# A change to a kernel

A Trainium2 kernel in Tile. Each change is traced through the code before it is run; then its result is given, and at the end why.

## The inputs

From the reference program:

~~~python
D_MODEL = 1024
BATCH = 1
SEQ = 512
DEPTH = 2
GRID_W = 64
NA_HEADS = 8
NA_HEAD_DIM = 64
NA_WIDTH = NA_HEADS * NA_HEAD_DIM
NA_ROWS = 8
NA_COLS = 16
Q_BLOCK_COLS = 16
KEY_BAND_COLS = Q_BLOCK_COLS + NA_COLS
N_COL_BLOCKS = GRID_W // Q_BLOCK_COLS
F_GROUPS = 4
F_GROUP_DIM = 128
F_WIDTH = F_GROUPS * F_GROUP_DIM
IN_COLS = 3 * NA_WIDTH + F_WIDTH + 2 * D_MODEL
D_FF = 2816
RMS_EPS = 1e-6
kernel_name = "hybrid_na_fnet_macaron_encoder"
_drawn_inputs = setup_inputs
def setup_inputs(seed: int = 0) -> dict:
    key = jax.random.key(seed)
    ks = jax.random.split(key, 20)
    L, D, F = DEPTH, D_MODEL, D_FF
    def w(k, shape, fan_in, mult=1.0):
        return jax.random.normal(k, shape, jnp.float32) * (mult * fan_in ** -0.5)
    def gain(k, shape):
        return 1.0 + 0.05 * jax.random.normal(k, shape, jnp.float32)
    return {
        "x": jax.random.normal(ks[0], (BATCH, SEQ, D), jnp.float32),
        "ffn1_norm": gain(ks[1], (L, D)),
        "ffn1_w_in": w(ks[2], (L, D, 2 * F), D),
        "ffn1_w_out": w(ks[3], (L, F, D), F),
        "mix_norm": gain(ks[4], (L, D)),
        "mix_w_in": w(ks[5], (L, D, IN_COLS), D),
        "mix_gate_bias": 0.1 * jax.random.normal(ks[6], (L, 2, D), jnp.float32),
        "na_rpb": 0.5 * jax.random.normal(ks[7], (L, NA_HEADS, 2 * NA_ROWS - 1, 2 * NA_COLS - 1), jnp.float32),
        "na_w_out": w(ks[8], (L, NA_WIDTH, D), NA_WIDTH),
        "f_w_out": w(ks[9], (L, F_WIDTH, D), F_WIDTH),
        "mix_w_o": w(ks[10], (L, D, D), D),
        "ffn2_norm": gain(ks[11], (L, D)),
        "ffn2_w_in": w(ks[12], (L, D, 2 * F), D),
        "ffn2_w_out": w(ks[13], (L, F, D), F),
        "final_norm": gain(ks[14], (D,)),
    }
def setup_inputs(seed=0):
    import zlib
    import numpy as np
    out = dict(_drawn_inputs(seed))
    spreads = {}
    factors = {'mix_gate_bias': 2.792}
    for name, (base, spread) in spreads.items():
        noise = np.random.default_rng([zlib.crc32(name.encode()), seed]).standard_normal(out[name].shape)
        drawn = base * np.exp(spread * noise) if base else spread * noise
        out[name] = __import__('jax').numpy.asarray(drawn.astype(out[name].dtype))
    for name, factor in factors.items():
        out[name] = (out[name] * factor).astype(out[name].dtype)
    return out
~~~

## The kernel

This version passes the check below. Parts that the changes do not touch are left out, as marked.

~~~python
from contextlib import ExitStack, nullcontext
import numpy as np
import concourse.bass as bass
import concourse.tile as tile
from concourse import mybir
from concourse._compat import with_exitstack
F32 = mybir.dt.float32
F32R = mybir.dt.float32r
BF16 = mybir.dt.bfloat16
I32 = mybir.dt.int32
AF = mybir.ActivationFunctionType
ALU = mybir.AluOpType
AX = mybir.AxisListType
P = 128
D = 1024
T = 512
L = 2
DT = D // P
TB = T // P
FF = 2816
FT = FF // P
ROWS, GW, CB = 8, 64, 8
NH, DH = 8, 64
EPS = 1e-6
NEG = -1.0e30
WARM = 9
AHEAD = 2
ORDER = (1, 5, 2, 6, 7, 3, 4)
FETCH = 8
BAND = (0, 1, 3, 4)
NB = 5
CHUNK = (((0, 1, 10), (2, 3, 4, 5), (6, 7, 8, 9)), ((11, 12, 13), (14, 15, 16, 17), (18, 19, 20, 21)))
PLACE = {f: (h, c, i) for h in range(2) for c in range(3) for i, f in enumerate(CHUNK[h][c])}
def _granules():
    names, at = [], {}
    def put(*key):
        at[key] = len(names)
        names.append(key)
# ... lines 39 to 73 left out
GRAN, GRAN_AT = _granules()
# ... lines 75 to 77 left out
):
    nc = tc.nc
    V, S, G, PE = nc.vector, nc.scalar, nc.gpsimd, nc.tensor
    cp = ctx.enter_context(tc.tile_pool(name="cp", bufs=1))
    sp = ctx.enter_context(tc.tile_pool(name="sp", bufs=1))
    np_ = ctx.enter_context(tc.tile_pool(name="np", bufs=1))
    wp = ctx.enter_context(tc.tile_pool(name="wp", bufs=1))
    kp = ctx.enter_context(tc.tile_pool(name="kp", bufs=1))
    pp = ctx.enter_context(tc.tile_pool(name="pp", bufs=8, space=bass.MemoryType.PSUM))
    dp = ctx.enter_context(tc.tile_pool(name="dp", bufs=2, space=bass.MemoryType.DRAM))
    uid = [0]
    def nm(s):
        uid[0] += 1
        return f"{s}_{uid[0]}"
    def slot(dt=F32, s="k", shape=(4, 256)):
        return kp.tile([P, *shape], dt, tag="k", name=nm(s), bufs=23)
    def hilo(s):
        t = slot(F32R, s, (2, T))
        return t[:, 0, :], t[:, 1, :]
    def bank(s="ps"):
        return pp.tile([P, T], F32, tag="ps", name=nm(s))
    def pair(s="ps"):
        return [bank(s), bank(s)]
    x = cp.tile([P, TB, D], F32, tag="x", name="x")
    gn = cp.tile([P, 6 * DT], F32, tag="gn", name="gn")
    idents = cp.tile([P, 2, P], F32, tag="ident", name="ident")
    ident, mirror = idents[:, 0, :], idents[:, 1, :]
    ones = cp.tile([P, 1], F32, tag="ones", name="ones")
# ... lines 106 to 110 left out
    for _ in range(WARM):
        PE.matmul(pw, warm[:, 0:P], warm, start=True, stop=True)
    class Raw:
        def __init__(self, key, n=1024, plus=None):
            self.key, self.n, self.plus, self.t = key, n, plus, None
        def load(self, parts=1):
            if self.t is None:
                self.t = raw_pool[0](self.n)
                for c in range(0, self.n, self.n // parts):
                    cs = slice(c, c + self.n // parts)
                    nc.sync.dma_start(out=self.t[:, cs], in_=wst[GRAN_AT[self.key]][:, cs])
                if self.plus:
                    G.dma_start(out=self.t, in_=wst[GRAN_AT[self.plus]][:, 0 : self.n], accum_op=ALU.add)
    class Item:
        def __init__(self, raw, add=None, neg=False, stage=0, parts=1, pieces=1, then=None):
            self.raw, self.add, self.neg, self.stage, self.parts = raw, add, neg, stage, parts
            self.pieces, self.then = pieces, then
        def load(self):
            self.raw.load(self.pieces)
            if self.add:
                self.add.load()
        def summed(self):
            if self.add:
                V.tensor_tensor(self.raw.t, self.raw.t, self.add.t, ALU.add)
                self.add = None
        def prep(self, nxt):
            n = self.raw.n
            hi = wp.tile([P, 1024], F32R, tag="whi", name=nm("whi"), bufs=3)[:, 0:n]
            lo = wp.tile([P, 1024], F32R, tag="wlo", name=nm("wlo"), bufs=3)[:, 0:n]
            t = self.raw.t
            self.summed()
            if self.neg:
                S.activation(hi, t, AF.Copy, scale=-1.0)
                self.last = V.scalar_tensor_tensor(lo, t, -1.0, hi.bitcast(F32), ALU.mult, ALU.subtract)
            else:
                for c in range(0, n, n // self.parts):
                    cs = slice(c, c + n // self.parts)
                    S.activation(hi[:, cs], t[:, cs], AF.Copy)
                    if nxt:
                        nxt.summed()
                    self.last = V.tensor_tensor(lo[:, cs], t[:, cs], hi[:, cs].bitcast(F32), ALU.subtract)
            if self.then:
                G.dma_start(out=t, in_=wst[GRAN_AT[self.then]][:, 0:n], accum_op=ALU.add)
            self.out = (hi, lo)
    def stage_items():
        items, st = [], 0
        def add(*a, **k):
            items.append(Item(*a, stage=st, **k))
        def strassen(s, name, idx, sizes, order, dma=False, behind=None):
            def key(q, g):
                return (s, name(q), idx, g) if g < 2 else (s, "h" + q, idx, 0)
            r = {}
            for q, q2 in (("a", None), ("b", None), ("c", "a"), ("d", "c")):
                r[q] = [Raw(key(q, g), n, q2 and key(q2, g)) for g, n in enumerate(sizes)]
            d2 = [Raw(key("d", g), n) for g, n in enumerate(sizes)]
            for m in order:
                for g in range(len(sizes)):
                    a, b, c, d = [r[q][g] for q in "abcd"]
                    if m == 1:
                        add(a, neg=True)
                    elif m == 2:
                        add(b)
                    elif m == 3:
                        add(d, None if dma else b)
                    elif m == 4:
                        add(d2[g])
                    elif m == 5:
                        add(d)
                    elif m == 6:
                        add(d, a, then=b.key if dma else None)
                    else:
                        add(c)
                for key in (behind or {}).get(m, ()):
                    add(Raw(key))
        def out_sizes(c):
            return (1024, 512) if c == 0 else (1024, 1024)
        def ffn(s):
            first = not items
            if first:
                for g in range(4):
                    add(Raw((s, "cl", g)), parts=2 if g < 2 else 1, pieces=2 if g == 0 else 1)
            for j in range(NB):
                order = (1, 2, 5, 6, 7, 3, 4) if first and j == 0 else (1, 5, 6, 2, 7, 3, 4)
                strassen(s, lambda q: q, j, (1024,) * (2 if first or j else 3), order)
            for order in ((1,), (2,), (5, 6, 7, 3), (4,)):
                for c in range(3):
                    strassen(s, lambda q: "o" + q, c, out_sizes(c), order)
        for l in range(L):
            ffn((l, 1))
            st += 1
            s = (l, 0)
            two = (1024, 1024)
            qk = [(s, "qk", g) for g in range(8)]
            strassen(s, lambda q: "u" + q, 0, two, (1, 5, 6, 2, 7, 3, 4), behind={5: qk[0:1], 6: qk[1:2], 2: qk[2:3]})
            for key in qk[3:] + [(s, "f", g) for g in range(4)]:
                add(Raw(key))
            st += 1
            for g in range(2):
                add(Raw((s, "n", 0, g)))
            for i in range(2):
                strassen(s, lambda q: "g" + q, i, two, ORDER, True)
            for g in range(2):
                add(Raw((s, "n", 1, g)))
            strassen(s, lambda q: "w" + q, 0, two, ORDER, True)
            ffn((l, 2))
        return items
    class Stream:
        def __init__(self):
            self.items = stage_items()
            self.pos = self.loaded = self.prepped = 0
            self.stage = 0
        def fetch(self, to):
            n = len(self.items)
            while self.loaded < min(to, n) and self.items[self.loaded].stage <= self.stage:
                self.items[self.loaded].load()
                self.loaded += 1
        def prep(self, to):
            n = len(self.items)
            while self.prepped < min(to, n) and self.items[self.prepped].stage <= self.stage:
                self.fetch(self.prepped + FETCH)
                ahead = self.items[self.prepped + 1 : min(self.prepped + 2, self.loaded)]
                self.items[self.prepped].prep(ahead[0] if ahead else None)
                self.prepped += 1
        def enter(self, stage):
            self.stage = stage
            self.fetch(self.prepped + FETCH)
        def finish_stage(self):
            self.prep(len(self.items))
        def next(self, ahead=AHEAD):
            self.prep(self.pos + 1 + ahead)
            it = self.items[self.pos]
            self.pos += 1
            return it.out
    ws = Stream()
    raw_pool = [None]
    def mm3(ps, lh, ll, rh, rl, start, stop, again=False):
        PE.matmul(ps, lh, rh, start=start, stop=False, skip_group_check=again)
        PE.matmul(ps, lh, rl, start=False, stop=False, skip_group_check=again)
        PE.matmul(ps, ll, rh, start=False, stop=stop, skip_group_check=again)
    def split(hi, lo, src, scale=None):
        if scale is None:
            S.activation(hi, src, AF.Copy)
            V.tensor_tensor(lo, src, hi.bitcast(F32), ALU.subtract)
            return
        S.activation(hi, src, AF.Copy, scale=scale)
        V.scalar_tensor_tensor(lo, src, scale, hi.bitcast(F32), ALU.mult, ALU.subtract)
    def small(s, n=8):
        return sp.tile([P, 8], F32, tag=s, name=nm(s), bufs=2)[:, 0:n]
    def rsqrt(ms, n):
        r, t = small("r", n), small("rt", n)
        V.tensor_single_scalar(t.bitcast(I32), ms.bitcast(I32), 1, ALU.logical_shift_right)
        V.tensor_scalar(r.bitcast(I32), t.bitcast(I32), -1.0, float(0x5F3759DF), ALU.mult, ALU.add)
        for _ in range(3):
            V.tensor_tensor(t, r, r, ALU.mult)
            V.scalar_tensor_tensor(t, t, -0.5, ms, ALU.mult, ALU.mult)
            V.scalar_tensor_tensor(r, t, 1.5, r, ALU.add, ALU.mult)
        return r
    class Norm:
        def __init__(self, idx):
            self.idx = idx
            self.mix = idx % 3 == 1
            self.ssq = small("ssq")
            self.inv = {}
            self.raw = {}
            self.due = []
            self.h = [None, None]
            self.l = [None, None]
        def squares(self, i, j, bs=(0, 1)):
            for tb in [2 * j + b for b in bs]:
                junk = sp.tile([P, T], BF16, tag="junk", name=nm("junk"), bufs=2)
                k = 4 * i + tb
                S.activation(junk, x[:, tb, i * T : (i + 1) * T], AF.Square, accum_out=self.ssq[:, k : k + 1])
        def tiles(self, i):
            if self.h[i] is None:
                self.h[i] = np_.tile([P, 4, T], F32R, tag="xh", name=nm("xh"), bufs=2)
                self.l[i] = np_.tile([P, 4, T], F32R, tag="xl", name=nm("xl"), bufs=2)
        def given(self, i, k, src):
            self.tiles(i)
            g = self.gain(4 * i + k)
            split(self.h[i][:, k, :], self.l[i][:, k, :], src, g)
            for j in range(2):
                if (i, j) not in self.raw:
                    self.raw[i, j] = slot(F32, "xr")
                V.tensor_scalar(self.raw[i, j][:, k, :], src[:, j * 256 : (j + 1) * 256], g, None, ALU.mult)
        def later(self, *quads):
            self.due += quads
        def settle(self):
            while self.due:
                self.quad(*self.due.pop(0))
        def quad(self, i, j):
            self.tiles(i)
            js = slice(j * 256, (j + 1) * 256)
            hq, lq = self.h[i][:, :, js], self.l[i][:, :, js]
            raw = self.raw[i, j] = slot(F32, "xr")
            for k2 in range(2):
                tr = bank("tr").rearrange("p (a b) -> p a b", a=2)
                for k in range(2):
                    d = (4 * i + 2 * k2 + k) * P
                    for b in range(2):
                        PE.transpose(tr[:, k, b * P : (b + 1) * P], x[:, 2 * j + b, d : d + P], ident)
                for k in range(2):
                    kt = 2 * k2 + k
                    S.activation(raw[:, kt, :], tr[:, k, :], AF.Copy, scale=self.gain(4 * i + kt))
            split(hq, lq, raw)
        def gain(self, kt):
            c = self.idx * DT + kt
            return gn[:, c : c + 1]
        def terms(self, tb):
            e, f = small("e", 1), small("ef", 1)
            V.tensor_scalar(e, self.ssq[:, tb : tb + 1], 1.0 / D, EPS, ALU.mult, ALU.add)
            V.tensor_scalar(f, e, -0.5, None, ALU.mult)
            return e, f
        def inverse(self, tb, e, f):
            b = self.ssq[:, 4 + tb : 5 + tb]
            q, mh, r, t = small("sq", 1), small("mh", 1), small("inv", 1), small("rt", 1)
            self.inv[tb] = r
            S.activation(q, b, AF.Sqrt, scale=1.0 / D, bias=e)
            yield
            V.tensor_scalar(mh, b, -0.5 / D, f, ALU.mult, ALU.add)
            V.reciprocal(r, q)
            yield
            V.tensor_scalar(t, r, r, mh, ALU.mult, ALU.mult)
            V.tensor_scalar(r, t, 1.5, r, ALU.add, ALU.mult)
            yield
        def inverses(self, a):
            ms, q, r, t = small("ms", 2), small("sq", 2), small("r", 2), small("rt", 2)
            for b in range(2):
                self.inv[a + b] = r[:, b : b + 1]
            V.tensor_tensor(ms, self.ssq[:, a : a + 2], self.ssq[:, 4 + a : 6 + a], ALU.add)
            yield
            V.tensor_scalar(ms, ms, 1.0 / D, EPS, ALU.mult, ALU.add)
            S.activation(q, ms, AF.Sqrt)
            yield
            V.reciprocal(r, q)
            yield
            V.tensor_tensor(t, r, r, ALU.mult)
            yield
            V.scalar_tensor_tensor(t, t, -0.5, ms, ALU.mult, ALU.mult)
            yield
            V.scalar_tensor_tensor(r, t, 1.5, r, ALU.add, ALU.mult)
            yield
        def rstd(self):
            ms = small("ms", 4)
            with tc.high_priority():
                V.tensor_tensor(ms, self.ssq[:, 0:4], self.ssq[:, 4:8], ALU.add)
                V.tensor_scalar(ms, ms, 1.0 / D, EPS, ALU.mult, ALU.add)
                self.r = rsqrt(ms, 4)
            if self.mix:
                pc = bank()
                PE.matmul(pc[:, 0:2], mirror, self.r[:, 3:1:-1], start=True, stop=True)
                self.rflip = small("rflip", 2)
                V.tensor_copy(self.rflip, pc[:, 0:2])
                return
            self.rh, self.r2 = small("rh", 4), small("r2", 4)
            V.tensor_single_scalar(self.rh, self.r, 0.5, ALU.mult)
            V.tensor_tensor(self.r2, self.r, self.r, ALU.mult)
        def spread(self, R):
            row = dp.tile([T], F32, tag="row", name=nm("row"))
            dst = bass.AP(tensor=row.tensor, offset=row.offset, ap=[[1, P], [P, 4]])
            G.dma_start(out=dst, in_=self.r)
            src = bass.AP(tensor=row.tensor, offset=row.offset, ap=[[0, P], [1, T]])
            G.dma_start(out=R, in_=src)
    def late_low(parts, again=False):
        for ps, lh, ll, rh, _, start, _ in parts:
            PE.matmul(ps, lh, rh, start=start, stop=False, skip_group_check=again)
            PE.matmul(ps, ll, rh, start=False, stop=False, skip_group_check=again)
        for ps, lh, _, _, rl, _, stop in parts:
            PE.matmul(ps, lh, rl, start=False, stop=stop, skip_group_check=again)
    def product(ps, acts, kts, start, stop=True, again=False, hook=None, by_block=False, ahead=AHEAD):
        h, l, off = acts
        n = (len(kts) + 1) // 2
        def granule(i, w, b):
            res = []
            for k, kt in enumerate(kts[2 * i : 2 * i + 2]):
                c, z = slice(off + b * P, off + (b + 1) * P), slice(k * T, (k + 1) * T)
                res.append((
                    ps[b], h[:, kt, c], l[:, kt, c], w[0][:, z], w[1][:, z], start and i + k == 0,
                    stop and 2 * i + k == len(kts) - 1,
                ))
            return res
        if by_block:
            w = [ws.next() for _ in range(n)]
            for b in range(2):
                for i in range(n):
                    late_low(granule(i, w[i], b), again)
            return
        for i in range(n):
            w = ws.next(AHEAD if i < n - 1 else ahead)
            if i < n - 1:
                late_low(granule(i, w, 0) + granule(i, w, 1), again)
            else:
                late_low(granule(i, w, 0), again)
                late_low(granule(i, w, 1), again)
            if hook and i == 0:
                hook()
# ... lines 406 to 420 left out
    def combo(dst, in0, in1, op, s):
        V.tensor_tensor(dst, in0, in1, op)
        return parts(dst, s)
    def parts(src, s):
        h, l = slot(F32R, s + "h"), slot(F32R, s + "l")
        split(h, l, src)
        return h, l, 0
    K4 = list(range(4))
    def snap(ps):
        t = slot(F32, "sn", (2, T))
        for b in range(2):
            S.activation(t[:, b, :], ps[b], AF.Copy)
        return t
    def less(ps, t):
        for b in range(2):
            res = V.tensor_tensor(t[:, b, :], ps[b], t[:, b, :], ALU.subtract)
        return res
    def combos(norm, t4):
        norm.tiles(0)
        norm.tiles(1)
        raw, hx, lx = norm.raw, norm.h, norm.l
        acts = {1: (hx[0], lx[0], 0), 2: (hx[1], lx[1], 0), 3: (hx[1], lx[1], 256)}
        if t4:
            acts[4] = (*t4, 0)
        def combine(m):
            if m == 5:
                V.tensor_tensor(raw[0, 0], raw[0, 0], raw[0, 1], ALU.subtract)
                acts[5] = parts(raw[0, 0], "t1")
            elif m == 7:
                V.tensor_tensor(raw[0, 1], raw[0, 1], raw[1, 1], ALU.subtract)
                acts[7] = parts(raw[0, 1], "t3")
            elif m == 6:
                V.tensor_tensor(raw[0, 0], raw[1, 1], raw[0, 0], ALU.add)
                acts[6] = parts(raw[0, 0], "t2")
            else:
                V.tensor_tensor(raw[1, 0], raw[1, 0], raw[0, 0], ALU.subtract)
                if t4:
                    split(*t4, raw[1, 0])
                else:
                    acts[4] = parts(raw[1, 0], "t4")
        return acts, combine
    def stage_ffn(norm, nxt, late):
        hx, lx = norm.h, norm.l
        at = {}
        def at_tile(h, j, c):
            if (h, j, c) not in at:
                at[h, j, c] = slot(F32, "at")
            return at[h, j, c]
        def to_at(a, j, f0, n):
            for q in range(0, n, 2):
                tr = bank("tr").rearrange("p (a b) -> p a b", a=2)
                for k in range(2):
                    for b in range(2):
                        PE.transpose(tr[:, k, b * P : (b + 1) * P], a[:, b, (q + k) * P : (q + k + 1) * P], ident)
                places = [PLACE[f0 + q + k] for k in range(2)]
                h, c, i = places[0]
                if places[1] == (h, c, i + 1):
                    S.activation(at_tile(h, j, c)[:, i : i + 2, :], tr, AF.Copy)
                else:
                    for k, (h, c, i) in enumerate(places):
                        S.activation(at_tile(h, j, c)[:, i, :], tr[:, k, :], AF.Copy)
        raw = norm.raw
        first = norm.idx == 0
        t4 = (hx[0][:, :, 256:512], lx[0][:, :, 256:512])
        pcl = [pair("cl"), pair("cl")] if first else None
        def plain(kt, w, kk, js):
            wh, wl = w
            c = slice(kk * T, (kk + 1) * T)
            i, k = divmod(kt, 4)
            parts = []
            for j in js:
                for b in range(2):
                    t = slice((2 * j + b) * P, (2 * j + b + 1) * P)
                    parts.append((pcl[j][b], hx[i][:, k, t], lx[i][:, k, t], wh[:, c], wl[:, c], kt == 0, kt == DT - 1))
            late_low(parts)
        acts, combine = combos(norm, t4)
        if first:
            for g in range(2):
                w = ws.next()
                for kk in range(2):
                    plain(2 * g + kk, w, kk, (0, 1))
            w2 = [ws.next(), ws.next()]
            for js in ((1,), (0,)):
                for g in range(2):
                    for kk in range(2):
                        plain(4 + 2 * g + kk, w2[g], kk, js)
            with tc.manual_schedule(engines={mybir.EngineType.DVE, mybir.EngineType.Activation}):
                b11, b12, b21, b22 = raw[0, 0], raw[0, 1], raw[1, 0], raw[1, 1]
                V.tensor_tensor(b11, b11, b12, ALU.subtract)
                V.tensor_tensor(b12, b12, b22, ALU.subtract)
                acts[5] = parts(b11, "t1")
                norm.squares(0, 0)
                norm.squares(1, 0)
                V.tensor_tensor(b22, b22, b11, ALU.add)
                acts[7] = parts(b12, "t3")
                V.tensor_tensor(b21, b21, b22, ALU.subtract)
                acts[6] = parts(b22, "t2")
                ws.prep(ws.pos + 3)
# ... lines 519 to 522 left out
        def plain_out():
            for j in range(2):
                th = slot(F32, "th", (2, 256))
                for b in range(2):
                    c = 2 * j + b
                    S.activation(th[:, b, :], pcl[j][b][:, 0:256], AF.Tanh, scale=norm.rh[:, c : c + 1])
                for b in range(2):
                    c = 2 * j + b
                    g, u = pcl[j][b][:, 0:256], pcl[j][b][:, 256:512]
                    V.scalar_tensor_tensor(th[:, b, :], th[:, b, :], 1.0, g, ALU.add, ALU.mult)
                    V.scalar_tensor_tensor(th[:, b, :], u, norm.r2[:, c : c + 1], th[:, b, :], ALU.mult, ALU.mult)
                late_at.append((th, j, 0, 2))
        def settle_at():
            while late_at:
                to_at(*late_at.pop(0))
        def gate(g, j):
            th = slot(F32, "th", (2, T))
            for b in range(2):
                c = 2 * j + b
                S.activation(th[:, b, :], g[:, b, :], AF.Tanh, scale=norm.rh[:, c : c + 1])
            V.scalar_tensor_tensor(th, th, 1.0, g, ALU.add, ALU.mult)
            return th
        def times(z, u, j):
            for b in range(2):
                c = 2 * j + b
                V.scalar_tensor_tensor(z[:, b, :], u[b], norm.r2[:, c : c + 1], z[:, b, :], ALU.mult, ALU.mult)
        def part(h, j, c):
            return at[h, j, c][:, 0 : len(CHUNK[0][c]), :]
        def hl(src, c, s):
            n = len(CHUNK[0][c])
            h, l = slot(F32R, s + "h"), slot(F32R, s + "l")
            split(h[:, 0:n, :], l[:, 0:n, :], src)
            return h, l, 0
        def comb(dst, in0, in1, op):
            V.tensor_tensor(dst, in0, in1, op)
            return dst
        def update(ps, i, j, sign, bs=(0, 1)):
            for b in bs:
                v = x[:, 2 * j + b, i * T : (i + 1) * T]
                V.scalar_tensor_tensor(v, ps[b], 0.25 * sign, v, ALU.mult, ALU.add)
# ... lines 563 to 575 left out
        def make(i):
            if i < len(steps) and i not in made:
                m, c, f = steps[i]
                made[i] = hl(f(), c, f"c{m}")
        def two(settle):
            pa = pair("A")
            product(pa, acts[1], K4, True)
            s1 = snap(pa)
            if settle:
                settle_at()
            pb = pair("B")
            product(pb, acts[5], K4, True)
            return pa, pb, s1, snap(pb)
        def second(s1):
            pc = pair("C")
            product(pc, acts[2], K4, True)
            less(pc, s1)
        def half_gate(g, j):
            r = R[:, j * 256 : (j + 1) * 256].unsqueeze(1).to_broadcast([P, 2, 256])
            th = slot(F32, "th", (2, 256))
            V.tensor_tensor(g, g, r, ALU.mult)
            S.activation(th, g, AF.Tanh, scale=0.5)
            V.scalar_tensor_tensor(g, th, 1.0, g, ALU.add, ALU.mult)
            return r
        def half_times(g, r, u, to, j):
            V.tensor_tensor(to, u, r, ALU.mult)
            V.tensor_tensor(at_tile(0, j, 0)[:, 0:2, :], g, to, ALU.mult)
        def first_block():
            f0 = 2
            def snap_T(ps):
                t = slot(F32, "sn", (2, 256))
                S.activation(t, ps.rearrange("p (m t) -> p m t", m=2), AF.Copy)
                return t
            def less_T(ps, t):
                V.tensor_tensor(t, ps.rearrange("p (m t) -> p m t", m=2), t, ALU.subtract)
# ... lines 611 to 658 left out
        if not first:
            R = slot(F32, "R", (2, T))[:, 0, :]
# ... lines 661 to 701 left out
        ps = {}
        for i, (m, c, _) in enumerate(steps):
# ... lines 704 to 791 left out
    def half(tb, i=None):
        c = slice(0, D) if i is None else slice(i * T, (i + 1) * T)
        return ob[tb][:, c], x[:, tb, c], gf[0][:, c], out[:, tb, c]
    def gained(tb, i):
        if tb not in ob:
            ob[tb] = slot(F32, "o", (D,))
        o_, v, g, _ = half(tb, i)
        V.tensor_tensor(o_, v, g, ALU.mult)
    def scaled(norm, tb):
        o_, _, _, to = half(tb)
        S.activation(o_, o_, AF.Copy, scale=norm.inv[tb])
        nc.sync.dma_start(out=to, in_=o_)
    def whole(norm, tb, i):
        if tb not in ob:
            ob[tb] = slot(F32, "o", (D,))
        o_, v, g, to = half(tb, i)
        V.scalar_tensor_tensor(o_, v, norm.inv[tb], g, ALU.mult, ALU.mult)
        nc.sync.dma_start(out=to, in_=o_)
    def stage_mixer(l, norm, nxt):
        mp = mix_pool[0]
        mir = mp.tile([P, P], F32R, tag="mir", name=nm("mir"), bufs=1)
        def tmp(dt=F32, s="x"):
            return mp.tile([P, T], dt, tag="tmp", name=nm(s), bufs=8)
        ch = mp.tile([P, 2, 2, P], F32R, tag="ch", name=nm("ch"), bufs=1)
        R = mp.tile([P, T], F32, tag="R", name=nm("R"), bufs=1)
# ... lines 817 to 819 left out
        dfs, rots = [], []
        def constants():
            for _ in range(2):
                dfs.append(hilo("dft"))
            rt = slot(F32, "rot", (2, T))
            for hl in range(2):
                for c in range(2):
                    tc.keep_in_program_order(G.dma_start(out=dfs[c][hl], in_=dft[hl, c]))
                src = bass.AP(tensor=rot.tensor, offset=rot.offset + hl * T, ap=[[0, P], [1, T]])
                rots.append(rt[:, hl, :])
                tc.keep_in_program_order(G.dma_start(out=rots[hl], in_=src))
        def proj_T(scale):
            ps = bank()
            wh, wl = ws.next()
            for kt in range(DT):
                c = slice(kt * P, (kt + 1) * P)
                mm3(ps, wh[:, c], wl[:, c], *xs[kt], kt == 0, kt == DT - 1)
            def out():
                t = tmp(s="q")
                V.tensor_tensor(t, ps, R, ALU.mult)
                hi, lo = hilo("q")
                split(hi, lo, t, scale)
                return hi, lo
            return out
        def proj_UV():
            acts, combine = combos(norm, None)
            pa = pair("A")
            product(pa, acts[1], K4, True)
            combine(5)
            s1 = snap(pa)
            pb = pair("B")
            product(pb, acts[5], K4, True)
            norm.settle()
            norm.rstd()
            norm.spread(R)
            combine(6)
            sb = snap(pb)
            q0 = proj_T(DH**-0.5)
            product(pa, acts[6], K4, False, again=True)
            s2 = snap(pa)
            combine(7)
            k0 = proj_T(None)
            pc = pair("C")
            product(pc, acts[2], K4, True)
            with tc.issue_after(less(pc, s1).ins):
                q[0] = q0()
            q1 = proj_T(DH**-0.5)
            combine(4)
            with tc.issue_after(ws.items[ws.prepped - 1].last.ins):
                k[0] = k0()
            product(pa, acts[7], K4, False, again=True)
            less(pa, sb)
            q[1] = q1()
            constants()
            product(pb, acts[3], K4, False, again=True)
            less(pb, s2)
            uh, ul = slot(F32R, "uh", (2, T)), slot(F32R, "ul", (2, T))
            split(uh, ul, s2)
            vt = [None] * 4
            def v_out(c, src):
                t = vt[c] = slot(F32R, "v", (2, T))
                split(t[:, 0, :], t[:, 1, :], src, norm.r[:, c : c + 1])
            for b in range(2):
                v_out(2 + b, sb[:, b, :])
            product(pa, acts[4], K4, False, again=True)
            us = []
            S.activation(mir, mirror, AF.Copy)
            for c in range(2):
                pm = bank()
                PE.matmul(pm, mir, uh[:, 1 - c, :], start=True, stop=False)
                PE.matmul(pm, mir, ul[:, 1 - c, :], start=False, stop=True)
                t = tmp(s="uf")
                S.activation(t, pm, AF.Copy, scale=norm.rflip[:, c : c + 1])
                both = []
                for op in (ALU.add, ALU.subtract):
                    w = tmp(s="ue")
                    V.scalar_tensor_tensor(w, s1[:, c, :], norm.r[:, c : c + 1], t, ALU.mult, op)
                    hi, lo = hilo("u")
                    split(hi, lo, w)
                    both.append((hi, lo))
                us.append(both)
            for b in range(2):
                v_out(b, pa[b])
            return us, vt
# ... lines 904 to 921 left out
        def four_ch(g):
            bh, bl = bt[g]
            p1, p2 = bank(), bank()
            mm3(p1[:, 0:258], ch[:, 0, 0, :], ch[:, 0, 1, :], bh[:, 0:258], bl[:, 0:258], True, True)
            mm3(p2[:, 0:256], ch[:, 1, 0, :], ch[:, 1, 1, :], bh[:, 256:512], bl[:, 256:512], True, True)
            qs = tmp(s="fq")
            V.memset(qs[:, 0:1], 0.0)
            S.activation(qs[:, 1:256], p2[:, 1:256], AF.Copy)
            y = tmp(s="fy")
            V.tensor_tensor(y[:, 0:256], p1[:, 0:256], qs[:, 0:256], ALU.subtract)
            V.tensor_copy(y[:, 256:257], p1[:, 256:257])
            V.tensor_tensor(y[:, 511:256:-1], p1[:, 1:256], qs[:, 1:256], ALU.add)
            hi, lo = hilo("y")
            yv = y.rearrange("p (r b c) -> p b r c", r=8, b=8)
            hv = hi.rearrange("p (b r c) -> p b r c", b=8, r=8)
            S.activation(hv, yv, AF.Copy)
            V.tensor_tensor(lo.rearrange("p (b r c) -> p b r c", b=8, r=8), yv, hv.bitcast(F32), ALU.subtract)
            yf.append((hi, lo))
        o, q, k, bms = [], {}, {}, {}
        def proj_q(hp):
            q[hp] = proj_T(DH**-0.5)()
        def proj_k(hp):
            k[hp] = proj_T(None)()
        def bias_for(hp):
            bms[hp] = []
            for e in range(2):
                res = mp.tile([P, 3, 256], F32, tag="bm", name=nm("bm"), bufs=4)
                nc.sync.dma_start(out=res, in_=bias_in[(l * NH + 2 * hp + e)])
                bms[hp].append(res)
        def att_scores(i):
            hp, pr = divmod(i, 2)
            (qh, ql), (kh, kl) = q[hp], k[hp]
            ps = [bank(), bank()]
            for jj in range(2):
                j = 2 * pr + jj
                ks = slice(BAND[j] * 64, BAND[j] * 64 + 256)
                qs = slice(j * P, (j + 1) * P)
                for i, (a, b) in enumerate(((qh, kh), (qh, kl), (ql, kh))):
                    for e in range(2):
                        r = slice(64 * e, 64 * e + 64)
                        PE.matmul(
                            ps[e][:, jj * 256 : (jj + 1) * 256], a[r, qs], b[r, ks], start=i == 0, stop=i == 2
                        )
            return ps
        def att_probs(i, ps):
            hp, pr = divmod(i, 2)
            s_ = [tmp(s="s"), tmp(s="s")]
            nmx = sp.tile([P, 4], F32, tag="nmx", name=nm("nmx"), bufs=4)
            sm = sp.tile([P, 4], F32, tag="sm", name=nm("sm"), bufs=4)
            rs = sp.tile([P, 4], F32, tag="rs", name=nm("rs"), bufs=4)
# ... lines 972 to 1019 left out
        sc, pt_ = {}, {}
        def att_outs(hp):
            o.append(hilo("o"))
            for i in (2 * hp, 2 * hp + 1):
                att_out(i, pt_.pop(i))
        def att_next(hp):
            if hp:
                for i in (2 * hp - 2, 2 * hp - 1):
                    pt_[i] = att_trans(sc.pop(i))
            if hp < 4:
                ps = [att_scores(i) for i in (2 * hp, 2 * hp + 1)]
                for i, p in zip((2 * hp, 2 * hp + 1), ps):
                    sc[i] = att_probs(i, p)
        def rows_of(src, tb, w):
            ps = bank()
            t = slice(tb * P, (tb + 1) * P)
            for kt, (h_, l_) in enumerate(src):
                wh, wl = w[kt // 2]
                c = slice((kt % 2) * T, (kt % 2 + 1) * T)
                mm3(ps, h_[:, t], l_[:, t], wh[:, c], wl[:, c], kt == 0, kt == 3)
            return ps
        fs, ns = {}, {}
        def fill(src, to, i, w=None):
            w = w or [ws.next(), ws.next()]
            for tb in range(TB):
                if tb % 2 == 0:
                    to[i, tb // 2] = slot(F32, "fs", (2, T))
                ps = rows_of(src, tb, w)
                S.activation(to[i, tb // 2][:, tb % 2, :], ps, AF.Copy)
                yield
        def gate_block(i, bias, acts, after):
            r = norm.r
            def arg(src, which, j):
                t = src if src is not None else slot(F32, "ga", (2, T))
                for b in range(2):
                    c = 2 * j + b
                    V.scalar_tensor_tensor(
                        t[:, b, :], pa[b] if src is None else t[:, b, :], r[:, c : c + 1],
                        bias[which][:, i * T : (i + 1) * T], ALU.mult, ALU.add,
                    )
                S.activation(t, t, AF.Tanh, scale=0.5)
                return t
            def gated(t, y):
                V.scalar_tensor_tensor(y, t, 1.0, y, ALU.add, ALU.mult)
            done = []
            def both(j):
                if j in done and (i, j) in ns:
                    V.tensor_tensor(fs[i, j], fs[i, j], ns[i, j], ALU.add)
                done.append(j)
            def with_f(t, j):
                gated(t, fs[i, j])
                both(j)
            def with_n(t, j):
                if (i, j) in ns:
                    gated(t, ns[i, j])
                    both(j)
                else:
                    ga[j] = t
# ... lines 1078 to 1110 left out
        def merge(i, ga, w, j):
            for b in range(2):
                ps = rows_of(o, 2 * j + b, w)
                g = ga[j][:, b, :]
                V.scalar_tensor_tensor(g, g, 1.0, ps, ALU.add, ALU.mult)
            V.tensor_tensor(ga[j], ga[j], fs[i, j], ALU.add)
        mq = {}
        def to_channels(i, ga, j):
            mq[i, j] = slot(F32, "mq")
            for q in range(2):
                tr = bank("tr").rearrange("p (a b) -> p a b", a=2)
                for k in range(2):
                    for b in range(2):
                        d = (2 * q + k) * P
                        PE.transpose(tr[:, k, b * P : (b + 1) * P], ga[j][:, b, d : d + P], ident)
                S.activation(mq[i, j][:, 2 * q : 2 * q + 2, :], tr, AF.Copy)
# ... lines 1127 to 1135 left out
        def f_rows():
            for i in range(2):
                yield from fill(yf, fs, i)
        f_fill = f_rows()
        def f_some(n):
            for _ in range(n):
                next(f_fill)
# ... lines 1143 to 1162 left out
        B = {(i, j): [z[i].bitcast(F32)[:, :, j * 256 : (j + 1) * 256] for z in (hx, lx)] for i in range(2) for j in range(2)}
        def minus(p, q, s):
            t = [slot(F32, s), slot(F32, s)]
            for z in range(2):
                V.tensor_tensor(t[z], p[z], q[z], ALU.subtract)
                yield t
            V.tensor_tensor(t[0], t[0], t[1], ALU.add)
            yield t
# ... lines 1171 to 1181 left out
        t12, _ = next(first)
# ... lines 1183 to 1189 left out
        acts = {1: (hx[0], lx[0], 0), 2: (hx[1], lx[1], 0), 3: (hx[1], lx[1], 256), 4: (hx[0], lx[0], 256)}
        def high(src, s):
            h = slot(F32R, s + "h")
            S.activation(h, src, AF.Copy)
            return h
        def low(h, src, s):
            l_ = slot(F32R, s + "l")
            V.tensor_tensor(l_, src, h.bitcast(F32), ALU.subtract)
            return h, l_, 0
        with tc.manual_schedule(engines={mybir.EngineType.DVE, mybir.EngineType.Activation}):
# ... lines 1200 to 1210 left out
        for _ in fill(o, ns, 0, w):
            pass
        def behind_weights():
            return tc.issue_after(ws.items[ws.prepped - 1].last.ins)
        def third_parts():
            with behind_weights():
                t3, _ = next(third)
                h3 = high(t3, "t3")
                acts[7] = low(h3, t3, "t3")
        def fourth():
            with behind_weights():
                V.tensor_tensor(t12, B[1, 0][0], t12, ALU.subtract)
                V.tensor_tensor(t12, t12, B[1, 0][1], ALU.add)
                split(hx[0][:, :, 256:512], lx[0][:, :, 256:512], t12)
# ... lines 1225 to 1232 left out
        pa = pair("wA")
        product(pa, a1, K4, True, hook=lambda: to_channels(1, ga1, 1))
# ... lines 1235 to 1240 left out
        pb = pair("wB")
# ... lines 1242 to 1246 left out
        pc = pair("wC")
        product(pc, a2, K4, True)
        with tc.manual_schedule(engines={mybir.EngineType.PE}):
# ... lines 1250 to 1263 left out
        product(pa, a4, K4, False, again=True, hook=lambda: nxt.quad(0, 1))
# ... lines 1265 to 1267 left out
    def put(ps, i, j, sign, bs=(0, 1)):
        for b in bs:
            v = x[:, 2 * j + b, i * T : (i + 1) * T]
            V.scalar_tensor_tensor(v, ps[b], 0.5 * sign, v, ALU.mult, ALU.add)
    scope = [None]
    mix_pool = [None]
    def ffn_raw(n):
        return scope_pool[0].tile([P, 1024], F32, tag="raw", name=nm("raw"), bufs=9)[:, 0:n]
    def mix_raw(n):
        return slot(F32, "raw", (1024,))
    scope_pool = [None]
    def swap_pools(kind, fetch=True):
# ... lines 1280 to 1283 left out
        scope_pool[0] = scope[0].enter_context(tc.tile_pool(name=name, bufs=1, reuse_waits="tile"))
# ... lines 1285 to 1291 left out
    S.dma_start(out=gn, in_=gains)
    swap_pools(0, False)
    norm = Norm(0)
    with tc.manual_schedule(engines={mybir.EngineType.SP}):
# ... lines 1296 to 1309 left out
        norm, nxt = nxt, Norm(3 * l + 2)
        stage_mixer(l, norm, nxt)
        norm, nxt = nxt, Norm(3 * l + 3)
        stage_ffn(norm, nxt, l == L - 1)
        norm = nxt
    scope[0].close()
def _units(w):
    k, m = w.shape
    return w.reshape(k // P, P, m // P, P).transpose(2, 0, 1, 3)
def _qk_granules(w_in):
    a = _units(w_in[:, 0:1024]).reshape(2, 4, DT, P, P).transpose(1, 0, 2, 3, 4).reshape(8, DT, P, P)
    return a.transpose(0, 2, 1, 3).reshape(8, P, DT * P)
def _wide(w, kts, c0):
    return np.concatenate([w[k * P : (k + 1) * P, c0 : c0 + T] for k in kts], axis=1)
# ... lines 1324 to 1352 left out
        _, v, u, ga, gf = np.split(wi, [1024, 1536, 2048, 3072], axis=1)
        for i, z in enumerate(_qk_granules(wi)):
            wst[GRAN_AT[s, "qk", i]] = z
        def four(name, i, w1, c1, w2, c2):
            for z in range(2):
                k1, k2 = (2 * z, 2 * z + 1), (4 + 2 * z, 5 + 2 * z)
                for q, m, c, k in (("a", w1, c1, k1), ("b", w1, c1, k2), ("c", w2, c2, k1), ("d", w2, c2, k2)):
                    wst[GRAN_AT[s, name + q, i, z]] = _wide(m, k, c)
# ... lines 1361 to 1369 left out
def _round12(a):
    b = np.ascontiguousarray(a, np.float32).view(np.uint32).astype(np.uint64)
    b = (b + 0x7FF + ((b >> 12) & 1)) & ~np.uint64(0xFFF)
    return b.astype(np.uint32).view(np.float32)
# ... lines 1374 to 1386 left out
def _constants():
# ... lines 1388 to 1395 left out
    rot = np.stack([np.tile(np.cos(phi), 2), np.tile(np.sin(phi), 2)]).astype(np.float32)
    full = cols.astype(np.float32)
    hi = _round12(full)
# ... lines 1399 to 1404 left out
def kernel(**inputs):
# ... lines 1406 to 1424 left out
    args = [nc.dram_tensor(k, v.shape, F32, kind="ExternalInput").ap() for k, v in arrays.items()]
    o = nc.dram_tensor("out_0_dram", (P, TB, D), F32, kind="ExternalOutput").ap()
# ... lines 1427 to 1433 left out
~~~

## The check

Each version is built for the chip and then run in the instruction-level simulator with its race detector on. The run must end, and the outputs must be finite and agree with the reference within bounds. A version can fail by a data race, a semaphore race, a deadlock, NaN or inf, wrong values, a read of memory that it has not written, or a refusal by the build. The simulator fills memory that was never written with NaN and refuses most reads of bytes that still belong to an earlier tile. Tile gives a tile its slot at its first write; tiles of one tag take their slots in the order in which the code first writes them, while other ready work may be reordered; a deadlock over slots is found when the kernel is built.

## Change 1, to the kernel above

~~~diff
--- before.py
+++ after.py
@@ -201,7 +201,7 @@
             s = (l, 0)
             two = (1024, 1024)
             qk = [(s, "qk", g) for g in range(8)]
-            strassen(s, lambda q: "u" + q, 0, two, (1, 5, 6, 2, 7, 3, 4), behind={5: qk[0:1], 6: qk[1:2], 2: qk[2:3]})
+            strassen(s, lambda q: "u" + q, 0, two, (1, 5, 6, 2, 7, 3, 4), True, behind={5: qk[0:1], 6: qk[1:2], 2: qk[2:3]})
             for key in qk[3:] + [(s, "f", g) for g in range(4)]:
                 add(Raw(key))
             st += 1
@@ -219,6 +219,7 @@
             self.items = stage_items()
             self.pos = self.loaded = self.prepped = 0
             self.stage = 0
+            self.depth = FETCH
         def fetch(self, to):
             n = len(self.items)
             while self.loaded < min(to, n) and self.items[self.loaded].stage <= self.stage:
@@ -227,13 +228,13 @@
         def prep(self, to):
             n = len(self.items)
             while self.prepped < min(to, n) and self.items[self.prepped].stage <= self.stage:
-                self.fetch(self.prepped + FETCH)
+                self.fetch(self.prepped + self.depth)
                 ahead = self.items[self.prepped + 1 : min(self.prepped + 2, self.loaded)]
                 self.items[self.prepped].prep(ahead[0] if ahead else None)
                 self.prepped += 1
         def enter(self, stage):
             self.stage = stage
-            self.fetch(self.prepped + FETCH)
+            self.fetch(self.prepped + self.depth)
         def finish_stage(self):
             self.prep(len(self.items))
         def next(self, ahead=AHEAD):
@@ -298,6 +299,8 @@
             while self.due:
                 self.quad(*self.due.pop(0))
         def quad(self, i, j):
+            self.quad_high(i, j)()
+        def quad_high(self, i, j):
             self.tiles(i)
             js = slice(j * 256, (j + 1) * 256)
             hq, lq = self.h[i][:, :, js], self.l[i][:, :, js]
@@ -311,7 +314,8 @@
                 for k in range(2):
                     kt = 2 * k2 + k
                     S.activation(raw[:, kt, :], tr[:, k, :], AF.Copy, scale=self.gain(4 * i + kt))
-            split(hq, lq, raw)
+            S.activation(hq, raw, AF.Copy)
+            return lambda: V.tensor_tensor(lq, raw, hq.bitcast(F32), ALU.subtract)
         def gain(self, kt):
             c = self.idx * DT + kt
             return gn[:, c : c + 1]
@@ -356,14 +360,15 @@
                 V.tensor_scalar(ms, ms, 1.0 / D, EPS, ALU.mult, ALU.add)
                 self.r = rsqrt(ms, 4)
             if self.mix:
-                pc = bank()
-                PE.matmul(pc[:, 0:2], mirror, self.r[:, 3:1:-1], start=True, stop=True)
-                self.rflip = small("rflip", 2)
-                V.tensor_copy(self.rflip, pc[:, 0:2])
                 return
             self.rh, self.r2 = small("rh", 4), small("r2", 4)
             V.tensor_single_scalar(self.rh, self.r, 0.5, ALU.mult)
             V.tensor_tensor(self.r2, self.r, self.r, ALU.mult)
+        def flip(self):
+            pc = bank()
+            PE.matmul(pc[:, 0:2], mirror, self.r[:, 3:1:-1], start=True, stop=True)
+            self.rflip = small("rflip", 2)
+            V.tensor_copy(self.rflip, pc[:, 0:2])
         def spread(self, R):
             row = dp.tile([T], F32, tag="row", name=nm("row"))
             dst = bass.AP(tensor=row.tensor, offset=row.offset, ap=[[1, P], [P, 4]])
@@ -443,21 +448,20 @@
         if t4:
             acts[4] = (*t4, 0)
         def combine(m):
-            if m == 5:
-                V.tensor_tensor(raw[0, 0], raw[0, 0], raw[0, 1], ALU.subtract)
-                acts[5] = parts(raw[0, 0], "t1")
-            elif m == 7:
-                V.tensor_tensor(raw[0, 1], raw[0, 1], raw[1, 1], ALU.subtract)
-                acts[7] = parts(raw[0, 1], "t3")
-            elif m == 6:
-                V.tensor_tensor(raw[0, 0], raw[1, 1], raw[0, 0], ALU.add)
-                acts[6] = parts(raw[0, 0], "t2")
-            else:
-                V.tensor_tensor(raw[1, 0], raw[1, 0], raw[0, 0], ALU.subtract)
-                if t4:
-                    split(*t4, raw[1, 0])
-                else:
-                    acts[4] = parts(raw[1, 0], "t4")
+            p, a, b, op = {
+                5: ((0, 0), (0, 0), (0, 1), ALU.subtract),
+                7: ((0, 1), (0, 1), (1, 1), ALU.subtract),
+                6: ((0, 0), (1, 1), (0, 0), ALU.add),
+                4: ((1, 0), (1, 0), (0, 0), ALU.subtract),
+            }[m]
+            V.tensor_tensor(raw[p], raw[a], raw[b], op)
+            if m != 4 or not t4:
+                acts[m] = (slot(F32R, f"t{m}h"), slot(F32R, f"t{m}l"), 0)
+            h, l, _ = acts[m]
+            S.activation(h, raw[p], AF.Copy)
+            yield
+            V.tensor_tensor(l, raw[p], h.bitcast(F32), ALU.subtract)
+            yield
         return acts, combine
     def stage_ffn(norm, nxt, late):
         hx, lx = norm.h, norm.l
@@ -493,7 +497,10 @@
                     t = slice((2 * j + b) * P, (2 * j + b + 1) * P)
                     parts.append((pcl[j][b], hx[i][:, k, t], lx[i][:, k, t], wh[:, c], wl[:, c], kt == 0, kt == DT - 1))
             late_low(parts)
-        acts, combine = combos(norm, t4)
+        acts, steps_of = combos(norm, t4)
+        def combine(m):
+            for _ in steps_of(m):
+                pass
         if first:
             for g in range(2):
                 w = ws.next()
@@ -838,40 +845,66 @@
                 t = tmp(s="q")
                 V.tensor_tensor(t, ps, R, ALU.mult)
                 hi, lo = hilo("q")
-                split(hi, lo, t, scale)
-                return hi, lo
+                if scale is None:
+                    S.activation(hi, t, AF.Copy)
+                else:
+                    S.activation(hi, t, AF.Copy, scale=scale)
+                def rest():
+                    if scale is None:
+                        V.tensor_tensor(lo, t, hi.bitcast(F32), ALU.subtract)
+                    else:
+                        V.scalar_tensor_tensor(lo, t, scale, hi.bitcast(F32), ALU.mult, ALU.subtract)
+                    return hi, lo
+                return rest
             return out
         def proj_UV():
             acts, combine = combos(norm, None)
-            pa = pair("A")
-            product(pa, acts[1], K4, True)
-            combine(5)
-            s1 = snap(pa)
-            pb = pair("B")
-            product(pb, acts[5], K4, True)
-            norm.settle()
-            norm.rstd()
-            norm.spread(R)
-            combine(6)
-            sb = snap(pb)
-            q0 = proj_T(DH**-0.5)
-            product(pa, acts[6], K4, False, again=True)
-            s2 = snap(pa)
-            combine(7)
-            k0 = proj_T(None)
-            pc = pair("C")
-            product(pc, acts[2], K4, True)
-            with tc.issue_after(less(pc, s1).ins):
+            ws.depth = 6
+            with tc.manual_schedule(engines={mybir.EngineType.DVE, mybir.EngineType.Activation}):
+                t = {5: combine(5)}
+                def step(m):
+                    if m not in t:
+                        t[m] = combine(m)
+                    next(t[m])
+                def t1():
+                    step(5)
+                    step(5)
+                pa = pair("A")
+                product(pa, acts[1], K4, True, hook=t1)
+                norm.rstd()
+                norm.spread(R)
+                ws.prep(ws.pos + 3)
+                low10 = norm.quad_high(*norm.due.pop(0))
+                s1 = snap(pa)
+                step(6)
+                pb = pair("B")
+                product(pb, acts[5], K4, True, hook=low10)
+                sb = snap(pb)
+                step(6)
+                q0 = proj_T(DH**-0.5)
+                step(7)
+                step(7)
+                product(pa, acts[6], K4, False, again=True)
+                s2 = snap(pa)
+                k0 = proj_T(None)
+                step(4)
+                q0 = q0()
+                step(4)
+                pc = pair("C")
+                product(pc, acts[2], K4, True)
                 q[0] = q0()
-            q1 = proj_T(DH**-0.5)
-            combine(4)
-            with tc.issue_after(ws.items[ws.prepped - 1].last.ins):
+                q1 = proj_T(DH**-0.5)
+                norm.flip()
+                k0 = k0()
+                less(pc, s1)
                 k[0] = k0()
-            product(pa, acts[7], K4, False, again=True)
-            less(pa, sb)
-            q[1] = q1()
-            constants()
-            product(pb, acts[3], K4, False, again=True)
+                product(pa, acts[7], K4, False, again=True)
+                q1 = q1()
+                constants()
+                less(pa, sb)
+                q[1] = q1()
+                product(pb, acts[3], K4, False, again=True)
+            ws.depth = FETCH
             less(pb, s2)
             uh, ul = slot(F32R, "uh", (2, T)), slot(F32R, "ul", (2, T))
             split(uh, ul, s2)
@@ -939,9 +972,9 @@
             yf.append((hi, lo))
         o, q, k, bms = [], {}, {}, {}
         def proj_q(hp):
-            q[hp] = proj_T(DH**-0.5)()
+            q[hp] = proj_T(DH**-0.5)()()
         def proj_k(hp):
-            k[hp] = proj_T(None)()
+            k[hp] = proj_T(None)()()
         def bias_for(hp):
             bms[hp] = []
             for e in range(2):
~~~

### Trace

1. The hunks, in order:
   - The `"u"` strassen call gains positional `True`, which binds to `dma`.
   - `Stream` gains `self.depth`, used in `prep` and `enter` instead of `FETCH`.
   - `quad` becomes `quad_high` plus a returned closure that writes `lq`.
   - The mirror matmul and `rflip` copy move from `rstd` to `flip` (one `ps` bank, one `small`).
   - `combine` becomes a two-step generator: high part, then low part (tag `k` slots).
   - `stage_ffn` wraps `combine` and exhausts the generator.
   - `proj_T` needs two calls: `ps*R` and high, then low.
   - `proj_UV` is reordered inside `tc.manual_schedule` for DVE and Activation, with `ws.depth = 6`.
   - `proj_q` and `proj_k` get a second call.

2. The `dma` flag. With order `(1, 5, 6, 2, 7, 3, 4)`, does item 3 still see d+a+b? At m=6, `add(d, a, then=b.key)` first forms d+a in `summed`, and `prep` makes hi and lo from it. Afterwards `G.dma_start(out=t, ..., accum_op=ALU.add)` adds granule b from DRAM. At m=3, `add(d, None)` splits d+a+b. The old path added `b` with a Vector op. `b` has no `plus`, so its tile equals the DRAM granule. The accumulating DMA is issued from GpSimd, which the Trainium skill's DMA page requires. The DMA writes the tracked tile `t` after its readers. The sum is the same.

3. Item order in the stage: m1 0-1, m5 2-3, qk0 4, m6 5-6, qk1 7, m2 8-9, qk2 10, m7 11-12, m3 13-14, m4 15-16. Does the new consumer order match? The products run 1, 5, then q0, 6, k0, 2, q1, 7, 3, and 4 after the block. Each `proj_T` takes one item and each product takes two. `ws.prep(ws.pos + 3)` after product 1 only prepares earlier. The match holds.

4. `combine` arithmetic. Step 5 gives raw00 = raw00-raw01, step 6 raw00 = raw11+raw00, step 7 raw01 = raw01-raw11, step 4 raw10 = raw10-raw00. The execution order remains 5, 6, 7, 4. In `combine(4)` with `t4`, `acts[4]` exists and is unpacked; without it, two slots are made. `raw[1, 0]` is looked up inside the generator on its first `next`. The name `low10` suggests the due quad is (1, 0), which then exists before `step(4)`. The lines that call `later` are left out, so whether exactly one quad is due is not shown.

5. Low parts. Does every product see its low operand? `acts[5]` gets both parts in the hook `t1`; `low10` runs in the hook of product 5, before product 2 reads `lx[1]`. The second `step(6)` precedes product 6, the second `step(7)` precedes product 7, and the second `step(4)` precedes product 4. `q0 = q0()` returns `rest`, and `q[0] = q0()` returns the pair; k0 and q1 do the same. Nothing is read unwritten here.

6. `flip` supplies `rflip` before its reader `scale=norm.rflip[:, c : c + 1]`. The matmul writes PSUM and Vector copies out of it, so the operands are legal. The operand source `self.r` was written by `rstd`.

7. PSUM slots. `pp` has `bufs=8` under the one tag `ps`, and every tile is one 2 KiB bank. Walk `proj_UV`:
   - `pa` takes 2; it is reused by products 6, 7 and 4, so it stays live: 2.
   - `quad_high` takes two `tr` banks, released by their activations: back to 2.
   - `pb` takes 2 and stays live until product 3 and `less(pb, s2)`: 4.
   - `q0 = proj_T(...)` takes 1: 5.
   - `k0 = proj_T(None)` takes 1: 6.
   - `q0 = q0()` runs `V.tensor_tensor(t, ps, R, ALU.mult)`, the last read of q0's bank: 5.
   - `pc = pair("C")` with product 2 takes 2: 7.
   - `q[0] = q0()` touches only SBUF: 7.
   - `q1 = proj_T(DH**-0.5)` takes 1: 8.
   - `norm.flip()` asks for `pc = bank()`: a ninth.

8. Can any of the eight be released before the flip matmul? The holders are pa (2), pb (2), k0, C (2) and q1.
   - pa and pb are accumulated into by products 7 and 3, written after `flip`.
   - k0's bank is last read by the `V.tensor_tensor` inside `k0 = k0()`, the line after `norm.flip()`.
   - C is last read by `less(pc, s1)`, one line further, on Vector.
   - q1's bank is last read in `q1 = q1()`, after product 7, on Vector.
   So every possible release is a Vector instruction written after `flip`, or lies behind later products.

9. Could Vector reach those instructions first? The block is `tc.manual_schedule(engines={DVE, Activation})`, which keeps the Vector instructions in their written order. `flip` ends with `V.tensor_copy(self.rflip, pc[:, 0:2])`, a Vector instruction ahead of all three releases. That copy needs the mirror matmul; the matmul needs a bank; the bank needs `k0()`'s multiply; the multiply stands behind the copy. The cycle is closed.

10. Could `flip`'s matmul obtain a bank earlier on PE, before q1's bank is taken? First writes within one tag follow code order, and q1's first matmul is written before `flip`. The older code allocated the mirror bank in `rstd`, when only pa and pb stayed live. It also left Vector free to run `less(pc, s1)` or `q0()` when the ninth request came. Both escapes are gone.

11. Tag `k` has 23 slots, and `mix_raw` draws from it too. Depth 6 instead of 8 lowers prefetch, while the early-high scheme keeps some slots longer. The slots already held by the mixer's hidden setup are not printed, so the total cannot be formed. `norm.spread(R)` precedes the first use of `R`, and `constants()` precedes the Fourier work. No second certain fault is visible.

12. Weighing. The value changes and low-part order close. The uncertain `k` total and the number of due quads rest on lines not printed. The PSUM cycle in steps 7 to 10 rests on printed lines and recurs in every mixer layer under any order of PE work. The forecast is that the build finds a slot deadlock on the `ps` tag at `norm.flip()`, before any value could be compared.

Verdict before the run: it deadlocks (chance of passing: 6 in 100).

### Result

The version deadlocked.

~~~text
DeadlockException: Deadlock detected!
Tile bm_760_3891 (needed by I-3892, InstDMACopy from kernel.py::982) is waiting for a slot of tag 'bm' of pool 'stage_526' (bufs=4); all of that tag's slots are held by bm_657_3410, bm_658_3412, bm_706_3649, bm_707_3651.
Tile ps_610_3221 (needed by I-3222, InstMatmult from kernel.py::369) is waiting for a slot of tag 'ps' of pool 'pp' (bufs=8); all of that tag's slots are held by A_552_2910, A_553_2911, B_573_2998, B_574_2999, C_598_3151, C_599_3152, ps_591_3113, ps_606_3190.
If the tiles on a line above must be live at the same time, raise bufs= for their tag or give some of them another tag.
  line 1460, in kernel: with tile.TileContext(nc) as tc:
~~~

## Trying a fix

Steps 7 to 9 found this: `ps_610` is the mirror bank of `norm.flip()`. A, B and C hold six of `bufs=8`, `ps_591` is k0 and `ps_606` q1. The repair tried here puts a Vector release before `flip`'s copy. The `bm_760` wait likely follows from the stalled work.

~~~diff
--- before.py
+++ after.py
@@ -895,8 +895,8 @@
                 q[0] = q0()
                 q1 = proj_T(DH**-0.5)
-                norm.flip()
                 k0 = k0()
                 less(pc, s1)
                 k[0] = k0()
+                norm.flip()
                 product(pa, acts[7], K4, False, again=True)
                 q1 = q1()
~~~

The multiply in `k0 = k0()` and both reads in `less(pc, s1)` now precede the mirror copy on Vector, so three banks are released and the mirror matmul finds one. `rflip` is still written before its readers after the block. No tile is added. The remaining risk is a hidden fault in the `k` tag's 23 slots or in the left-out lines; the message names no wait on `k`, which makes a pass likely. Chance of passing: 80 in 100.

The patched version passed the check.

The pass confirms that moving `norm.flip()` behind the releases clears the deadlock, and the check finds no other fault; the patched version was not run on a chip. The patch cures the fault for the check. It gives up only the mirror copy's early place in the Vector order. By the bank count, directly after `k0 = k0()` or before `q1 = proj_T(DH**-0.5)` would also do; neither place was run.

## Why change 1 failed

The rule, from the code and the message: when every bank of tag `ps` is held, the reads that could free one must not all stand, in a fixed Vector order, behind a copy whose matmul waits for a bank, or depend on work behind that copy. In the passing kernel the mirror lines stood in `rstd`, before q0, k0, C and q1 took banks, and neither `rstd` nor `proj_UV` opened a manual schedule.

On a chip. The build stops while the instructions are being ordered, so no program exists and nothing reaches a chip.

The trace in hindsight. The forecast was right, and by the real cause. Step 7 decided it by counting eight live banks before `flip`, and steps 8 and 9 closed the cycle.

Step 9 rested on `tc.manual_schedule` keeping Vector in written order, an inference from the name; both results agree with it. Step 4 guessed from the name `low10` that quad (1, 0) is due, and the lines calling `later` are left out. Step 11 left the `k` total open; the patched version passed with the same slots and the same depth. The trace did not foresee the `bm` line, which is gone with the cycle.

To carry over. When a small PSUM user is moved into a block whose Vector order is fixed, count the banks live at that point. If all are held, check that some bank's last read can run without waiting for the user's own Vector read.
